# A change to a kernel

A Trainium2 kernel in raw Bass. Each change is traced through the code before it is run; then its result is given, and at the end why.

## The inputs

From the reference program:

~~~python
D_MODEL = 1024
BATCH = 1
SEQ = 256
DEPTH = 2
D_A = 512
CONV_WIDTH = 3
H_B = 4
DK_B = 128
DV_B = 128
D_BK = H_B * DK_B
D_BV = H_B * DV_B
HGRN_CHUNK = 16
G_C = 4
GC_CH = 128
D_C = G_C * GC_CH
SGU_CHUNK = 128
D_FF = 2816
N_EXPERTS = 8
TOP_K = 2
D_FF_EXPERT = 2816
N_DENSE = (DEPTH + 1) // 2
N_MOE = DEPTH // 2
N_IN = 3 * D_A + 2 * D_BK + 2 * D_BV + 2 * D_C + 3 * D_MODEL
EPS = 1e-6
LB_FLOOR = 1e-30
kernel_name = "hybrid_conv_hgrn2_gmlp_moe_adaln"
_drawn_inputs = setup_inputs
def setup_inputs(seed: int = 0) -> dict:
    key = jax.random.key(seed)
    ks = jax.random.split(key, 32)
    f32 = jnp.float32
    def nrm(k, shape, scale):
        return jax.random.normal(k, shape, f32) * scale
    return {
        "x": nrm(ks[0], (BATCH, SEQ, D_MODEL), 1.0),
        "c": nrm(ks[1], (BATCH, D_MODEL), 1.0),
        "ada_w": nrm(ks[2], (DEPTH, D_MODEL, 6 * D_MODEL), D_MODEL ** -0.5),
        "ada_b": nrm(ks[3], (DEPTH, 6 * D_MODEL), 0.02),
        "norm_mix_w": 1.0 + nrm(ks[4], (DEPTH, D_MODEL), 0.02),
        "norm_ffn_w": 1.0 + nrm(ks[5], (DEPTH, D_MODEL), 0.02),
        "w_in": nrm(ks[6], (DEPTH, D_MODEL, N_IN), D_MODEL ** -0.5),
        "conv_w": nrm(ks[7], (DEPTH, CONV_WIDTH, D_A), CONV_WIDTH ** -0.5),
        "hgrn_lb_logits": nrm(ks[8], (DEPTH, D_BK), 0.5),
        "hgrn_norm_w": 1.0 + nrm(ks[9], (DEPTH, D_BV), 0.02),
        "sgu_norm_w": 1.0 + nrm(ks[10], (DEPTH, D_C), 0.02),
        "sgu_w": nrm(ks[11], (DEPTH, G_C, SGU_CHUNK, SGU_CHUNK), SGU_CHUNK ** -0.5),
        "sgu_b": 1.0 + nrm(ks[12], (DEPTH, G_C, SGU_CHUNK), 0.1),
        "w_br_a": nrm(ks[13], (DEPTH, D_A, D_MODEL), D_A ** -0.5),
        "w_br_b": nrm(ks[14], (DEPTH, D_BV, D_MODEL), D_BV ** -0.5),
        "w_br_c": nrm(ks[15], (DEPTH, D_C, D_MODEL), D_C ** -0.5),
        "w_o": nrm(ks[16], (DEPTH, D_MODEL, D_MODEL), D_MODEL ** -0.5),
        "ffn_w1": nrm(ks[17], (N_DENSE, D_MODEL, D_FF), D_MODEL ** -0.5),
        "ffn_w3": nrm(ks[18], (N_DENSE, D_MODEL, D_FF), D_MODEL ** -0.5),
        "ffn_w2": nrm(ks[19], (N_DENSE, D_FF, D_MODEL), D_FF ** -0.5),
        "moe_router_w": nrm(ks[20], (N_MOE, D_MODEL, N_EXPERTS), D_MODEL ** -0.5),
        "moe_router_b": nrm(ks[21], (N_MOE, N_EXPERTS), 0.01),
        "moe_w1": nrm(ks[22], (N_MOE, N_EXPERTS, D_MODEL, D_FF_EXPERT), D_MODEL ** -0.5),
        "moe_w3": nrm(ks[23], (N_MOE, N_EXPERTS, D_MODEL, D_FF_EXPERT), D_MODEL ** -0.5),
        "moe_w2": nrm(ks[24], (N_MOE, N_EXPERTS, D_FF_EXPERT, D_MODEL), D_FF_EXPERT ** -0.5),
        "final_norm_w": 1.0 + nrm(ks[25], (D_MODEL,), 0.02),
    }
def setup_inputs(seed=0):
    import zlib
    import numpy as np
    out = dict(_drawn_inputs(seed))
    spreads = {}
    factors = {'hgrn_lb_logits': 3.821,
     'hgrn_norm_w': 14.009,
     'sgu_norm_w': 17.71,
     'moe_router_b': 33.455,
     'final_norm_w': 7.944,
     'norm_ffn_w': 3.29}
    for name, (base, spread) in spreads.items():
        noise = np.random.default_rng([zlib.crc32(name.encode()), seed]).standard_normal(out[name].shape)
        drawn = base * np.exp(spread * noise) if base else spread * noise
        out[name] = __import__('jax').numpy.asarray(drawn.astype(out[name].dtype))
    for name, factor in factors.items():
        out[name] = (out[name] * factor).astype(out[name].dtype)
    return out
~~~

## The kernel

This version passes the check below. Parts that the changes do not touch are left out, as marked.

~~~python
from contextlib import ExitStack
import concourse.bass as bass
from concourse import mybir
P = 128
F32 = mybir.dt.float32
F32R = mybir.dt.float32r
I32 = mybir.dt.int32
U32 = mybir.dt.uint32
U8 = mybir.dt.uint8
ALU = mybir.AluOpType
ACT = mybir.ActivationFunctionType
AX_X = mybir.AxisListType.X
T = 256
TT = T // P
D = 1024
KD = D // P
HB = 4
FF = 2816
NF = FF // P
NE = 8
DEPTH = 2
# ... lines 22 to 36 left out
BRANCHES = ["a", "c", "b"]
ADA_B, LB_ROW, NA_ROWS = 0, 96, 104
NMIX, NFFN, CONV, HNW, SNW, NB_ROWS = 0, 16, 32, 56, 64, 72
PIECE = 1024
GROUPS = [list(range(4 * g, min(4 * g + 4, NF))) for g in range(-(-NF // 4))]
HID_PIECES = [8 if len(g) == 4 else 4 for g in GROUPS]
HID = sum(HID_PIECES)
NPC = HID + NF
RAW = 11
SPL = 6
AHEAD = SPL - 1
assert NPC % RAW == 0 and NPC % SPL == 0 and NPC % 3 == 0
NADA = 6 * DEPTH
START = [(s, h, p) for h in range(2) for s in (1, 0) for p in range(4)]
DIRECT = [(1, 0, 2), (0, 0, 2)]
PRODUCTS = [piece for piece in START if piece not in DIRECT]
START_GROUPS = HEAD_GROUPS[:2]
START_UNITS = [(0, g, j) for g in START_GROUPS for j in range(2)]
ADA_ORDER = [0, 1, 2, 3, 4, 5, 6, 7, 11, 8, 9, 10]
FFN_ADA = [5, 6, 7]
# ... lines 57 to 63 stand in the diff
assert sum(FFN_TAKE) == KD * len(FFN_ADA)
FFN_SUMS = {next(p for p in range(NF // 2) if sum(FFN_TAKE[:p + 1]) >= KD * (n + 1)) + 1: s
            for n, s in enumerate(FFN_ADA)}
G_END = [sum(HID_PIECES[:g + 1]) for g in range(len(GROUPS))]
G_W1 = [G_END[g] - HID_PIECES[g] // 2 for g in range(len(GROUPS))]
GATHER_AT = HID + 8
LAST_TURN = 2
def unit_plan():
    plan = [("c", "D")] + [(("x", j), "A") for j in range(4)] + [(("vec", 0), "A")]
    for l in range(DEPTH):
        for g in HEAD_GROUPS:
            plan += [((l, g, j), "A" if g in ("f", "ab", "ac", "i", "u") else "D") for j in range(2)]
            if l == 0 and g == "q":
                plan += [(("wt", 0), "D"), (("wt", 1), "D")]
        for b in BRANCHES:
            plan += [((l, "gate" + b, j), "A") for j in range(4)]
            plan += [((l, "y" + b, j), "D") for j in range(4)]
        plan += [((l, "wo", j), "D") for j in range(4)]
        if l == 0:
            plan += [(("ffn", j), "D") for j in range(NF)] + [(("mod", s), "D") for s in DOWN_ADA]
    plan += [("logits", "D"), ("rank", "D")]
    plan += [(("htok", j), "A") for j in range(4)] + [(("xtok", j), "A") for j in range(4)]
    plan += [(("g2", j), "A") for j in range(2)]
    return plan
def event_plan():
    plan = []
    for l in range(DEPTH):
        if l == 0:
            plan += [((0, "norm1"), "A"), (("half", 0), "D"), (("half", 1), "D")]
        else:
# ... lines 94 to 101 stand in the diff
    plan += [("gather0", "tokens")]
    return plan
UNITS = unit_plan()
EVENTS = event_plan()
UNIT_AT = {k: n for n, (k, _) in enumerate(UNITS)}
EVENT_AT = {k: n for n, (k, _) in enumerate(EVENTS)}
def unit_signals():
    used = direct = 0
    signal = {}
    for key, _ in UNITS:
        kind = key[1] if len(key) == 3 and isinstance(key, tuple) else key[0]
        if kind in START_GROUPS and key[0] == 0:
            used += 1
            signal[key] = ("used", used, used)
        elif kind in ("i", "v", "ffn"):
            used += 4 if key[-1] % 2 == 0 else 0
            signal[key] = ("used", used, used)
        elif kind in HEAD_GROUPS or kind in ("gatea", "gateb", "gatec", "wo", "ya", "yb", "yc"):
            used += 1 if kind[0] == "y" else 2
# ... lines 121 to 129 stand in the diff
def dense_pieces():
    sections = iter(ADA_ORDER)
    out = []
    def section():
        s = next(sections)
        return [(("ada", k), "ada_w", s // 6, k * P, (s % 6) * D, PIECE) for k in range(KD)]
    section(), section()
    for h in range(2):
        for piece in START:
            s, half, p = piece
            if half == h:
                kind = ("mod", DIRECT.index(piece)) if piece in DIRECT else ("start", PRODUCTS.index(piece))
                out.append((kind, "ada_w", 0, 2 * p * P, s * D + 512 * h, 512))
        if h:
            out += [("split", "w_in", 0, h * 512, COLS[g] + 256 * j, 256) for g in START_GROUPS for j in range(2)]
    for l in range(DEPTH):
# ... lines 146 to 160 left out
        for b in BRANCHES:
            gates = [("split", "w_in", l, q * 512, GATE0[b] + 256 * j, 256) for j in range(4) for q in range(2)]
            ada = section() if b != BRANCHES[0] else []
            for q, gate in enumerate(gates):
                out += [gate] + ada[q:q + 1]
            out += [("split", "w_br_" + b, l, 0, 256 * j, 256) for j in range(4)]
        out += [("split", "w_o", l, q * 512, 256 * j, 256) for j in range(4) for q in range(2)]
        if l == 0:
            ada = sum((section() for _ in FFN_ADA), [])
            for pair in range(NF // 2):
                out += [("split", w, 0, q * 512, 256 * pair, 256) for w in ("ffn_w1", "ffn_w3") for q in range(2)]
                out += ada[:FFN_TAKE[pair]]
                ada = ada[FFN_TAKE[pair]:]
            assert not ada
            ada = sum((section() for _ in DOWN_ADA), [])
            for f in range(NF):
                out += [("split", "ffn_w2", 0, f * P, 0, PIECE)] + ada[:DOWN_TAKE[f]]
                ada = ada[DOWN_TAKE[f]:]
    assert next(sections, None) is None
# ... lines 180 to 182 left out
SPLIT_POS = [pos for pos, p in enumerate(PIECES) if p[0] == "split"]
ADA_POS = [pos for pos, p in enumerate(PIECES) if p[0][0] in ("ada", "start")]
MOD_POS = [pos for pos, p in enumerate(PIECES) if p[0][0] == "mod"]
# ... lines 186 to 188 left out
ADA_DONE = {s: START_ADA + KD * n for n, s in enumerate(s for s in ADA_ORDER if s != 1)}
ZERO_AT = {SPLIT_POS[NSPLIT - 4 * (3 * len(BRANCHES) + 2) + 8 + 2 * n]: b for n, b in enumerate(ZERO_BLOCKS)}
FFN_END = SIGNAL["ffn", NF - 1][2]
assert len(SPLIT_POS) == NSPLIT and len(ADA_POS) == NADA * KD - len(DIRECT)
def emptied(plan, upto, who):
    return sum(1 for _, w in plan[:upto + 1] if w == who)
def program(nc, x, c, ada_w, ada_b, norm_mix_w, norm_ffn_w, w_in, conv_w, lb_logits, hgrn_norm_w,
# ... lines 196 to 198 left out
    with ExitStack() as ctx:
# ... lines 200 to 207 left out
        raw = sb("raw", [P, RAW, PIECE])
# ... lines 209 to 213 left out
        hidE = sb("hidE", [P, 2, NF, CAP], F32R)
        xE = sb("xE", [P, 2, KD, CAP], F32R)
        sb("spare", [P, max(3 * KD * T - 2 * (NF + KD) * CAP, 0) + 2])
        adacc = sb("adacc", [P, D])
        xT = sb("xT", [P, KD, T])
        sig = sb("sig", [P, 4, 512])
        with ExitStack() as ffn:
            hid_hi = ffn.enter_context(nc.sbuf_tensor("hid_hi", [P, NF + 2, T], F32R))
            hid_16 = ffn.enter_context(nc.sbuf_tensor("hid_16", [P, 16, T], F32R))
        work = sb("work", [P, 10, 1024])
# ... lines 224 to 228 left out
        mod = sb("mod", [P, DEPTH, 48])
        wm = sb("wm", [P, DEPTH, 2, KD])
        cact = sb("cact", [P, KD])
        lbs = sb("lbs", [P, DEPTH, 3, HB])
        ident = sb("ident", [P, P])
        ones = sb("ones", [P, P])
# ... lines 235 to 258 left out
        FB, KB, QB, GB, QT, KT, ITOK, AB, AC, AH = (work[:, j, :] for j in range(10))
        VTOK, UB, GS, YB, OSQ, OSD = AB, AC, KB, FB, KT, QT
        hid_lo = [hid_16[:, f, :] for f in range(16)] \
            + [yS[:, f // HB, f % HB, :] for f in range(NF - 16)]
# ... lines 263 to 267 left out
        def whole(n):
            return work[:, (0, 1, 2, 6)[n], :]
        htok = work[:, 0:2, :]
        oacc = work[:, 4:6, :]
        ye = work[:, 6, :]
        scf = sc[:, :, :, :].rearrange("p a b c -> p (a b c)")
# ... lines 274 to 279 stand in the diff
        fwbc = adacc[:, :]
        xrow1 = work[:, 9, :]
        yg = work[:, 0:4, :]
        xrows = nc.dram_tensor("token_rows", (XROWS, D), F32, kind="Internal").ap()
        yrows = nc.dram_tensor("expert_rows", (YROWS, D), F32, kind="Internal").ap()
        s_small = sem("small_loaded")
        s_x = sem("x_loaded")
        s_more = sem("later_small_loaded")
        s_fw = sem("finalw_loaded")
# ... lines 289 to 295 left out
        s_afree = sem("ada_products")
# ... lines 297 to 309 left out
        s_ev = sem("event_ready")
        s_eA = sem("act_event_emptied")
        s_eD = sem("dve_event_emptied")
# ... lines 313 to 348 left out
        s_raw = [sem(f"piece{i}_loaded") for i in range(RAW)]
# ... lines 350 to 382 left out
        def _(sp):
# ... lines 384 to 389 left out
            def released(pos):
                use = PIECES[pos][0]
                if use == "split":
                    sp.wait_ge(s_lo, ordinal[pos] + 1)
                elif use[0] in ("ada", "start"):
                    sp.wait_ge(s_afree, ada_n[pos] + 1)
                else:
                    sp.wait_ge(s_mpc, use[1] + 1)
            for pos, (_, name, l, row, col, cols) in enumerate(PIECES):
# ... lines 399 to 402 left out
                sp.dma_start(raw[:, pos % RAW, :].rearrange("p (k n) -> p k n", k=k), src) \
                    .then_inc(s_raw[pos % RAW], 16)
# ... lines 405 to 428 left out
            def load_piece(n, k, src):
                slot = (RAW0 + n) % RAW
                sp.dma_start(raw[:, slot, :].rearrange("p (k n) -> p k n", k=k), src).then_inc(s_raw[slot], 16)
            def first_pieces(i, e):
                for n, (k, src) in enumerate(item_sources(e)[:RAW]):
                    sp.lower_ap(src)
                    sp.wait_ge(s_lo, (i - 1) * NPC + (NSPLIT + NPC - RAW + n + 1))
                    load_piece(n, k, src)
            def other_pieces(i, e):
                for n, (k, src) in list(enumerate(item_sources(e)))[RAW:]:
                    sp.lower_ap(src)
                    sp.wait_ge(s_lo, i * NPC + (NSPLIT + n - RAW + 1))
                    load_piece(n, k, src)
            for n, (k, src) in enumerate(item_sources(0)[:RAW]):
                released(RAW0 - RAW + n)
# ... lines 444 to 460 left out
        def _(pool):
# ... lines 462 to 467 left out
            pool.memset(ones[:, :], 1.0).then_inc(s_const, 1)
# ... lines 469 to 485 left out
            pool.wait_ge(s_ev, EVENT_AT[(0, "o")] + 1)
            pool.memset(sc[:, :, :, :], 0.0).then_inc(s_sc, 1)
            pool.wait_ge(s_ev, EVENT_AT["down1"] + 1)
            pool.memset(work[:, 4:6, :], 0.0).then_inc(s_cleared, 1)
            pool.wait_ge(s_ev, EVENT_AT[(1, "o")] + 1)
            pool.memset(sc[:, :, :, :], 0.0).then_inc(s_zero, 1)
            pool.wait_ge(s_zero, 1)
# ... lines 493 to 499 stand in the diff
            for k in range(2):
                for tt in range(TT):
                    pool.indirect_dma_start(xrows, bass.IndirectOffsetOnAxis(rowi[:, 0, 2 * k + tt:2 * k + tt + 1], 0),
                                            htok[:, tt, :], None).then_inc(s_xst, 16)
            pool.wait_ge(s_xst, 64)
# ... lines 505 to 515 left out
            pool.tensor_tensor(stored[:, :], ones[:, 0:1], ones[:, 0:1], ALU.add).then_inc(s_allst, 1)
# ... lines 517 to 523 left out
        def _(pe):
            units, events, pieces = [0], [0], [0]
            def open_unit(key):
                n = units[0]
                assert UNITS[n][0] == key, (key, UNITS[n])
                if n >= 4:
                    who = UNITS[n - 4][1]
                    pe.wait_ge(s_uA if who == "A" else s_uD, emptied(UNITS, n - 4, who))
                units[0] += 1
                return psU[n % 4]
            def open_event(key):
                n = events[0]
                assert EVENTS[n][0] == key, (key, EVENTS[n])
                if n >= 2:
                    who = EVENTS[n - 2][1]
                    pe.wait_ge(s_eA if who == "A" else s_eD, emptied(EVENTS, n - 2, who))
                events[0] += 1
                return psA[2 * (n % 2)], psA[2 * (n % 2) + 1]
            def mm(o, a, b, start, stop):
                return pe.matmul(o, a, b, start=start, stop=stop, skip_group_check=True)
# ... lines 544 to 549 left out
            def tile(o, w, k, cols, first, end, x=None):
                for wp, hp in PASSES:
                    last = mm(o, w[wp][:, cols:cols + P], (x or hS)[:, hp, k, :], first and (wp, hp) == PASSES[0],
                              end and (wp, hp) == PASSES[-1])
                return last
            def project(key, chunk=None):
                for j in range(2):
                    bank = open_unit(key(j))
# ... lines 558 to 567 left out
            def project_rows(key):
                banks = [open_unit(key(tt)) for tt in range(TT)]
                for q in range(4):
                    w = next_split()
                    for tt in range(TT):
                        for kk in range(2):
                            for wp, hp in ((0, 0), (1, 0), (0, 1)):
                                last = mm(banks[tt][:, :], hS[:, hp, 2 * q + kk, tt * P:(tt + 1) * P],
# ... lines 576 to 580 left out
            def stat_pair(bank, count, j):
                pe.wait_ge(s_sq, 4 * (count - 2) + j + 1)
                for k in range(2):
                    last = mm(bank[:, 0:T], ones[:, :], sig[:, j, k * T:(k + 1) * T], j == 0 and k == 0,
                              j == 3 and k == 1)
                if j == 3:
                    last.then_inc(s_ev, 1)
                return last
# ... lines 589 to 599 stand in the diff
                pos = MOD_POS[n]
                bank = psA[2 * (EVENT_AT["half", h] % 2) + 1 - s]
                pe.wait_ge(s_uD, emptied(UNITS, UNIT_AT["c"], "D"))
                pe.wait_ge(s_raw[pos % RAW], 16 * (pos // RAW + 1))
                for kk in range(2):
                    for m in range(4):
                        last = mm(bank[:, m:m + 1], raw[:, pos % RAW, (4 * kk + m) * P:(4 * kk + m + 1) * P],
                                  cact[:, 2 * p + kk:2 * p + kk + 1], kk == 0 and m == 0, False)
                last.then_inc(s_mpc, 1)
            def half_section(s, h):
                acc = ada1 if s else adacc
                bank = psA[2 * (EVENT_AT["half", h] % 2) + 1 - s]
                first = (s, h) not in [piece[:2] for piece in DIRECT]
                pe.wait_ge(s_afree, max(i for i, piece in enumerate(PRODUCTS) if piece[:2] == (s, h)) + 1)
                for m in range(4):
                    last = mm(bank[:, m:m + 1], acc[:, (4 * h + m) * P:(4 * h + m + 1) * P], ones[:, 0:1],
                              first, m == 3)
                    first = False
                last.then_inc(s_half if s else s_ev, 1)
            def row_factors(bank):
                pe.wait_ge(s_rdiag, 1)
                for tt in range(TT):
                    last = mm(bank[:, tt * P:(tt + 1) * P], factor[:, tt, :], ident[:, :], tt == 0, tt == TT - 1)
                last.then_inc(s_ev, 1)
            def start_units():
                keys = [(0, g, j) for g in START_GROUPS for j in range(2)]
                banks = []
                for n, key in enumerate(keys):
                    banks.append(open_unit(key))
                    pe.wait_ge(s_whole[n], 16)
                    for m in range(2):
                        for k in range(4):
                            if n == 0 and m == 0 and k % 2 == 0:
                                pe.wait_ge(s_hf, k // 2 + 1)
                            mm(banks[n][:, m * T:(m + 1) * T], whole(n)[:, k * 256 + m * P:k * 256 + (m + 1) * P],
                               merged[:, k, :], m == 0 and k == 0, False)
                    if n == 2:
                        open_event(("half", 1))
# ... lines 638 to 647 left out
            def level(l, j):
# ... lines 649 to 652 left out
                banks = open_event((l, "lev", j))
                ks, qs = (KB, QB) if j == 0 else (KT, QT)
                for tt in range(TT if j < NLEV - 1 else 1):
                    for h in range(HB):
                        s0 = h * T + tt * P
                        t0 = s0 if j < NLEV - 1 else h * T + P
                        last = mm(banks[tt][:, h * P:(h + 1) * P], ks[:, s0:s0 + P], qs[:, t0:t0 + P], True, True)
                last.then_inc(s_ev, 1)
            def sgu_mix(l):
# ... lines 662 to 668 left out
                last.then_inc(s_ev, 1)
            def attend(l):
                pe.wait_ge(s_eD, emptied(EVENTS, EVENT_AT[(l, "lev", NLEV - 1)], "D"))
                pe.wait_ge(s_uA, emptied(UNITS, UNIT_AT[(l, "i", 1)], "A"))
                banks = open_event((l, "o"))
                for h in range(HB):
# ... lines 675 to 677 left out
                    mm(o[:, col:col + P], v0, sc[:, 0, h, :], True, True)
                    mm(o[:, col + P:col + T], v0, sc[:, 2, h, :], True, False)
                    last = mm(o[:, col + P:col + T], v1, sc[:, 1, h, :], False, True)
                last.then_inc(s_ev, 1)
            def head_stat(l):
                pe.wait_ge(s_osq, l + 1)
                banks = open_event((l, "ostat"))
                for j in range(2):
                    last = mm(banks[j][:, :], ones[:, :], OSQ[:, j * 512:(j + 1) * 512], True, True)
                last.then_inc(s_ev, 1)
            def mixer(l):
                if l == 0:
                    bank, _ = open_event((0, "norm1"))
                    open_event(("half", 0))
# ... lines 692 to 718 left out
                for n, b in enumerate(BRANCHES):
                    for gg in range(2):
                        for _ in project(lambda j: (l, "gate" + b, 2 * gg + j)):
                            pass
                    for j in range(4):
                        bank = open_unit((l, "y" + b, j))
                        if j == 0:
                            pe.wait_ge(s_yl, 3 * l + n + 1)
                        w = next_split()
                        for m in range(2):
                            for k in range(4):
# ... lines 730 to 741 stand in the diff
                    for q in range(2):
                        w = next_split()
                        for m in range(2):
                            for kk in range(4):
                                if j == 0 and m == 0:
                                    chunk_m(4 * q + kk)
                                last = tile(bank[:, m * T:(m + 1) * T], w, 4 * q + kk, kk * 256 + m * P,
# ... lines 749 to 755 stand in the diff
                    for which in range(2):
                        for q in range(2):
                            w = next_split()
                            for m in range(2):
                                for kk in range(4):
# ... lines 761 to 766 left out
                    if pair in FFN_SUMS:
                        ada_sum(FFN_SUMS[pair])
                for key in ("down0", "down1"):
                    banks = open_event(key)
# ... lines 771 to 774 left out
                def down(f, w, ms):
                    for m in ms:
                        for wp, hp in PASSES:
                            last = mm(four[m // 2][:, (m % 2) * T:(m % 2 + 1) * T], w[wp][:, m * P:(m + 1) * P],
                                      hid_lo[f] if hp else hid_hi[:, f, :], f == 0 and m % 2 == 0 and (wp, hp) == (0, 0),
                                      f == NF - 1 and (wp, hp) == PASSES[-1])
                    return last
                for f in range(BANKWISE):
# ... lines 783 to 790 stand in the diff
                    if j == 3:
                        stat, _ = open_event((1, "norm1"))
                        stat_pair(stat, 3, 0)
                    for f, w in zip(range(BANKWISE, NF), ws):
                        if j == 3:
                            down(f, w, (6,))
                            last = down(f, w, (7,))
                            last.then_inc(s_used if f < NF - 1 else s_ev, 1)
                        else:
                            last = down(f, w, (2 * j, 2 * j + 1))
                    if j < 3:
                        last.then_inc(s_dn if j % 2 == 0 else s_ev, 1)
# ... lines 803 to 808 stand in the diff
                    bank = open_unit(("wt", l))
                    for g in range(HB):
                        last = pe.transpose(bank[:, g * P:(g + 1) * P], wrow[:, l, g, :], ident[:, :])
                    last.then_inc(s_unit, 1)
            pe.wait_ge(s_const, 2)
            pe.wait_ge(s_c, 16)
            pe.transpose(open_unit("c")[:, 0:KD], stackC[0:KD, :], ident[0:KD, 0:KD]).then_inc(s_unit, 1)
            pe.wait_ge(s_x, 16)
            for j in range(4):
                bank = open_unit(("x", j))
# ... lines 819 to 824 left out
            bank = open_unit(("vec", 0))
# ... lines 826 to 831 left out
            bank = open_unit("logits")
            for tt in range(TT):
                for k in range(KD):
                    if tt == 0:
                        pe.wait_ge(s_hh, 3 * KD // 2 + k // 2 + 1)
                    last = mm(bank[:, tt * NE:(tt + 1) * NE], merged[:, k, tt * P:(tt + 1) * P], rtw[:, k, :],
# ... lines 838 to 840 left out
            bank = open_unit("rank")
            mm(bank[:, 0:NE], tri[:, :], route[:, 0, 0:NE], True, True)
            mm(bank[:, NE:2 * NE], ones[:, :], route[:, 0, 0:NE], True, False)
            mm(bank[:, NE:2 * NE], tri[:, :], route[:, 0, NE:2 * NE], False, True)
            mm(bank[:, 2 * NE:3 * NE], ones[:, :], route[:, 0, 0:NE], True, False)
            mm(bank[:, 2 * NE:3 * NE], ones[:, :], route[:, 0, NE:2 * NE], False, True).then_inc(s_unit, 1)
            for key, src in (("htok", merged), ("xtok", xT)):
                for j in range(4):
                    bank = open_unit((key, j))
# ... lines 850 to 855 left out
            for j in range(2):
                bank = open_unit(("g2", j))
                for m in range(4):
                    last = mm(bank[:, m * P:(m + 1) * P], g2col[:, (4 * j + m) * P:(4 * j + m + 1) * P], ident[:, :], True, True)
                last.then_inc(s_unit, 1)
            def gather(banks):
                for m in range(KD):
                    for tt in range(TT):
                        last = mm(banks[m // 4][:, (m % 4) * CAP:(m % 4 + 1) * CAP], htok[:, tt, m * P:(m + 1) * P],
# ... lines 865 to 880 left out
            pe.wait_ge(s_uA, emptied(UNITS, UNIT_AT[("htok", 3)], "A"))
            gather(open_event("gather0")).then_inc(s_ev, 1)
            assert (units[0], events[0], pieces[0]) == (len(UNITS), len(EVENTS), NSPLIT)
            pe.wait_ge(s_uA, emptied(UNITS, len(UNITS), "A"))
# ... lines 885 to 940 left out
        def _(act):
# ... lines 942 to 947 left out
            def high_parts(upto):
                for n in range(split_now[0], min(upto, NSPLIT)):
                    pos = SPLIT_POS[n]
                    act.wait_ge(s_raw[pos % RAW], 16 * (pos // RAW + 1))
                    if n >= SPL:
                        act.wait_ge(s_used, n - SPL + 1)
                    copy(split[:, n % SPL, 0, :], raw[:, pos % RAW, :]).then_inc(s_hi, 1)
                split_now[0] = max(split_now[0], min(upto, NSPLIT))
            def unit(key):
                kind, count, used = SIGNAL[key]
# ... lines 958 to 964 left out
                act.wait_ge(s_used if kind == "used" else s_unit, count)
                return psU[UNIT_AT[key] % 4]
            def event(key):
                n = EVENT_AT[key]
                act.wait_ge(s_ev, n + 1)
# ... lines 970 to 977 left out
            act.activation(cact[:, :], unit("c")[:, 0:KD], ACT.Sigmoid).then_inc(s_cact, 1)
# ... lines 979 to 988 left out
            def start_norm():
                std(vst[:, 2:4], vst[:, 0:2], D).then_inc(s_rms, 1)
                bank, _ = event((0, "norm1"))
                copy(rstd[:, :], bank[:, 0:T]).then_inc(s_eA, 1)
                for h in range(2):
                    high_parts(h)
                    act.wait_ge(s_eD, emptied(EVENTS, EVENT_AT["half", h], "D"))
# ... lines 996 to 1006 left out
            def norm(l, second):
                used = SIGNAL[l, "wo", 3][2] if second else FFN_END + NF if l else 0
# ... lines 1009 to 1011 left out
                for j in range(4):
# ... lines 1013 to 1017 left out
                    elif l:
                        act.wait_ge(s_eD, emptied(EVENTS, EVENT_AT[f"down{j // 2}"], "D"))
                    act.activation(sig[:, j, :], xT[:, 2 * j:2 * j + 2, :].rearrange("p a b -> p (a b)"),
                                   ACT.Square).then_inc(s_sq, 1)
                bank, _ = event((l, "norm2" if second else "norm1"))
                std(rstd[:, :], bank[:, 0:T], D).then_inc(s_eA, 1)
                high_parts(used + (SPL if second else 4))
                for k in range(KD):
                    act.wait_ge(s_xr, KD * (2 * l + second) + k + 1)
# ... lines 1027 to 1034 left out
            def mixer(l):
# ... lines 1036 to 1039 left out
                for g in HEAD_GROUPS:
                    for j in range(2):
# ... lines 1042 to 1044 left out
                        if g == "f":
                            act.activation(half(FB, j), bank[:, :], ACT.Sigmoid)
                            act.activation(half(KB, j), bank[:, :], ACT.Sigmoid, scale=-1.0).then_inc(s_uA, 1)
# ... lines 1048 to 1096 left out
            def item_high(i, n):
                pos = RAW0 + n
                act.wait_ge(s_raw[pos % RAW], i * (16 * NPC // RAW) + 16 * (pos // RAW + 1))
                act.wait_ge(s_used, i * NPC + (USED0 + n - SPL + 1))
                copy(split[:, (NSPLIT + n) % SPL, 0, :], raw[:, pos % RAW, :]).then_inc(s_hi, 1)
# ... lines 1102 to 1105 left out
            act.activation(prob[:, 2:4], cur[:, 0:2], ACT.Sigmoid, scale=-1.0).then_inc(s_prob, 1)
# ... lines 1107 to 1145 left out
            for tt in range(TT):
                act.wait_ge(s_add, 2 * tt + 2)
                act.activation(work[:, 8 + tt, :], oacc[:, tt, :], ACT.Square, accum_out=vst[:, tt:tt + 1]).then_inc(s_a, 1)
# ... lines 1149 to 1152 left out
        def _(dve):
# ... lines 1154 to 1160 left out
            def low_parts(upto):
                for n in range(split_now[0], min(upto, NSPLIT)):
                    dve.wait_ge(s_hi, n + 1)
                    TTN(split[:, n % SPL, 1, :], raw[:, SPLIT_POS[n] % RAW, :],
                        split[:, n % SPL, 0, :].bitcast(F32), ALU.subtract).then_inc(s_lo, 1)
                split_now[0] = max(split_now[0], min(upto, NSPLIT))
            def unit(key):
                kind, count, used = SIGNAL[key]
                upto = used + (2 if key in START_UNITS else AHEAD - 1)
                if used:
                    low_parts(upto)
                dve.wait_ge(s_used if kind == "used" else s_unit, count)
# ... lines 1173 to 1177 left out
            def event(key):
                n = EVENT_AT[key]
                dve.wait_ge(s_ev, n + 1)
                return psA[2 * (n % 2)], psA[2 * (n % 2) + 1]
            TTN, TS, STT = dve.tensor_tensor, dve.tensor_scalar, dve.scalar_tensor_tensor
            BV = NA_ROWS
            link(dve.memset(eps[:, :], EPS))
            link(dve.memset(work[:, 4:6, :], 0.0))
            link(dve.memset(items[:, :], 0.0))
            dve.wait_ge(s_const, 9)
            xor = work[:, 0, 0:P].bitcast(I32)
            above = work[:, 1, 0:P]
# ... lines 1190 to 1192 left out
            for j in range(8):
                link(STT(work[:, 2, j * P:(j + 1) * P], xor, float(2 ** j), above, ALU.is_ge, ALU.mult))
            link(dve.tensor_copy(masks[:, 0, :], ident[:, :]))
            settle()
            for j in range(1, 8):
                a = work[:, 2, (j - 1) * P:j * P]
                ins = TTN(masks[:, j, :], a, work[:, 2, j * P:(j + 1) * P], ALU.subtract)
# ... lines 1200 to 1203 left out
            TTN(cact[:, :], cact[:, :], unit("c")[:, 0:KD], ALU.mult).then_inc(s_uD, 1)
# ... lines 1205 to 1207 left out
            def lower_bounds():
                dve.wait_ge(s_cact, 2)
                dve.wait_ge(s_rows, 1)
                link(TS(lbs[:, 1, 0, :], lbs[:, 1, 0, :], 0.0, 1.0, ALU.max, ALU.min))
                settle()
                link(TS(lbs[:, 1, 1, :], lbs[:, 1, 0, :], -1.0, 1.0, ALU.mult, ALU.add))
                link(TS(lbs[:, 1, 2, :], lbs[:, 1, 0, :], LB_FLOOR, None, ALU.max))
                settle()
            def product(s, k):
# ... lines 1217 to 1232 stand in the diff
                bank = unit(("mod", s)) if unit_sum else event(("ada", s))[0]
                dst = mod[:, l, 8 * part:8 * part + 8]
                TTN(dst, bank[:, 0:KD], vecs[:, ADA_B + 8 * s:ADA_B + 8 * s + 8],
                    ALU.add).then_inc(s_uD if unit_sum else s_eD, 1)
                if part in (1, 4):
                    second = part // 4
                    if unit_sum:
                        unit_done(("mod", s))
                    else:
                        dve.wait_ge(s_eD, emptied(EVENTS, EVENT_AT[("ada", s)], "D"))
                    w = BV + (NFFN if second else NMIX) + KD * l
                    STT(wm[:, l, second, :], dst, 1.0, vecs[:, w:w + KD], ALU.add, ALU.mult).then_inc(s_mod, 1)
            def sum_squares(l):
                dve.wait_ge(s_sq, 8 * l + 2)
                link(TTN(sig[:, 0, :], sig[:, 0, :], sig[:, 1, :], ALU.add))
                dve.wait_ge(s_sq, 8 * l + 3)
                settle()
                link(TTN(sig[:, 0, :], sig[:, 0, :], sig[:, 2, :], ALU.add))
                settle()
                TTN(sig[:, 0, 0:T], sig[:, 0, 0:T], sig[:, 0, T:2 * T], ALU.add).then_inc(s_sqsum, 1)
# ... lines 1253 to 1260 stand in the diff
                    STT(merged[:, k, :], xT[:, k, :], wm[:, l, second, k:k + 1], rstd[:, :], ALU.mult,
                        ALU.mult).then_inc(s_xr, 1)
                    if k in (3, 5, 7) and (l, second) != (1, 1):
                        norm_low(l, second, k - 3)
                if (l, second) != (1, 1):
                    norm_low(l, second, KD - 2)
            def start_products(ns):
                for n in ns:
                    s, h, p = PRODUCTS[n]
                    pos = ADA_POS[n]
                    acc = (ada1 if s else adacc[:, :])[:, 512 * h:512 * (h + 1)]
                    dve.wait_ge(s_raw[pos % RAW], 16 * (pos // RAW + 1))
                    for kk in range(2):
                        src, by = raw[:, pos % RAW, 512 * kk:512 * (kk + 1)], cact[:, 2 * p + kk:2 * p + kk + 1]
                        if (p, kk) == (0, 0):
                            link(TS(acc, src, by, None, ALU.mult))
                        elif kk == 0:
                            dve.wait_ge(s_afree, n)
                            link(STT(acc, src, by, acc, ALU.mult, ALU.add))
                        else:
                            settle()
                            STT(acc, src, by, acc, ALU.mult, ALU.add).then_inc(s_afree, 1)
            def modulate_half(s, h):
                if s:
                    dve.wait_ge(s_half, h + 1)
                    bank = psA[2 * (EVENT_AT["half", h] % 2)]
                else:
                    bank = event(("half", h))[1]
                dst = mod[:, 0, 8 * s + 4 * h:8 * s + 4 * h + 4]
                TTN(dst, bank[:, 0:4], vecs[:, ADA_B + 8 * s + 4 * h:ADA_B + 8 * s + 4 * h + 4], ALU.add).then_inc(s_v if s else s_eD, 1)
                if s:
# ... lines 1292 to 1294 left out
                    STT(wm[:, 0, 0, 4 * h:4 * h + 4], dst, 1.0, vecs[:, w:w + 4], ALU.add, ALU.mult).then_inc(s_mod, 1)
            def start_chunks(h):
                dve.wait_ge(s_mod, h + 1)
                for k in range(4 * h, 4 * h + 4):
                    STT(merged[:, k, :], xT[:, k, :], wm[:, 0, 0, k:k + 1], rstd[:, :], ALU.mult,
                        ALU.mult).then_inc(s_xr, 1)
            def start_norm():
# ... lines 1302 to 1309 left out
                link(TS(factor[:, 0, :], ones[:, :], vst[:, 4:5], None, ALU.mult))
                settle()
                TS(factor[:, 1, :], ones[:, :], vst[:, 5:6], None, ALU.mult).then_inc(s_rdiag, 1)
                start_products([5])
                modulate_half(1, 0)
                dve.wait_ge(s_eA, emptied(EVENTS, EVENT_AT[(0, "norm1")], "A"))
# ... lines 1316 to 1330 left out
            def norm_low(l, second, first):
                dve.wait_ge(s_hh, 4 * (2 * l + second) + first // 2 + 1)
                dve.wait_ge(s_xr, KD * (2 * l + second) + first + 2)
                for k in (first, first + 1):
                    sh = 24 * second + k
                    ins = STT(hS[:, 1, k, :], merged[:, k, :], mod[:, l, sh:sh + 1], hS[:, 0, k, :].bitcast(F32),
                              ALU.add, ALU.subtract)
# ... lines 1338 to 1343 left out
            def prepare(l, j):
                h = 2 ** (j - 1)
                F, G, q, k, qt, kt = (b.rearrange("p (n c h) -> p n c h", c=2, h=h) for b in (FB, GB, QB, KB, QT, KT))
                if j > 1:
                    dve.wait_ge(s_ev, EVENT_AT[(l, "lev", j - 1)] + 1)
# ... lines 1349 to 1366 left out
            def keep_scores(l, j):
# ... lines 1368 to 1370 left out
                else:
                    dve.wait_ge(s_eD, emptied(EVENTS, EVENT_AT[(l, "lev", j - 1)], "D"))
# ... lines 1373 to 1383 left out
            SIG0 = [0, 4 + NF]
            def turn_gating():
                for l in range(DEPTH):
                    bank = unit(("wt", l))
                    for g in range(HB):
                        ins = TTN(wT[:, l, g, :], bank[:, g * P:(g + 1) * P], tri[:, :], ALU.mult)
                    ins.then_inc(s_uD, 1)
# ... lines 1391 to 1396 stand in the diff
                    start_norm()
                    low_parts(4)
                settle()
                link(dve.memset(GB, 1.0))
                for h in range(HB):
                    if h % 2 == 0:
                        lows_beside((l, "f", h // 2))
                    dve.wait_ge(s_uA, emptied(UNITS, UNIT_AT[(l, "f", h // 2)], "A"))
                    o = slice(h * T, (h + 1) * T)
                    link(TS(FB[:, o], FB[:, o], lbs[:, l, 1, h:h + 1], lbs[:, l, 2, h:h + 1], ALU.mult, ALU.add))
                    link(TS(KB[:, o], KB[:, o], lbs[:, l, 1, h:h + 1], None, ALU.mult))
# ... lines 1408 to 1420 left out
                for j in range(2):
                    bank = unit((l, "ah", j))
                    dve.wait_ge(s_uA, emptied(UNITS, UNIT_AT[(l, "ac", j)], "A"))
# ... lines 1424 to 1429 left out
                for cc in range(4):
                    link(TS(y[:, cc, :], z[:, cc, :], vecs[:, cw + cc:cw + cc + 1], None, ALU.mult))
                for back in (1, 2):
                    settle()
                    for cc in range(4):
                        w = cw + 4 * back + cc
                        link(STT(y[:, cc, back:T], z[:, cc, 0:T - back], vecs[:, w:w + 1], y[:, cc, back:T],
                                 ALU.mult, ALU.add))
# ... lines 1438 to 1445 left out
                for j in range(2):
# ... lines 1447 to 1452 left out
                    TS(half(VTOK, j), bank[:, :], vst[:, 4 + j:5 + j], None, ALU.mult).then_inc(s_uD, 1)
# ... lines 1454 to 1466 left out
                dve.wait_ge(s_eD, emptied(EVENTS, EVENT_AT[(l, "sgu")], "D"))
                dve.wait_ge(s_uA, emptied(UNITS, UNIT_AT[(l, "u", 1)], "A"))
# ... lines 1469 to 1478 left out
                dve.wait_ge(s_eA, emptied(EVENTS, EVENT_AT[(l, "ostat")], "A"))
# ... lines 1480 to 1487 left out
                dve.wait_ge(s_eD, emptied(EVENTS, EVENT_AT[(l, "o")], "D"))
                unit_done((l, "g", 1))
                for h in range(HB):
                    w = BV + HNW + HB * l + h
                    o = slice(h * T, (h + 1) * T)
                    ins = STT(YB[:, o], YB[:, o], vecs[:, w:w + 1], GS[:, o], ALU.mult, ALU.mult)
# ... lines 1494 to 1505 left out
                for n, b in enumerate(BRANCHES):
# ... lines 1507 to 1510 left out
                    for j in range(4):
                        bank = unit((l, "y" + b, j))
                        dve.wait_ge(s_uA, emptied(UNITS, UNIT_AT[(l, "gate" + b, j)], "A"))
# ... lines 1514 to 1516 left out
                        else:
                            TTN(sig[:, j, :], sig[:, j, :], bank[:, :], ALU.mult).then_inc(s_uD, 1)
                            unit_done((l, "y" + b, j))
                            if n == 2:
                                dve.wait_ge(s_mg, 8 * l + j + 1)
                            TTN(m, m, sig[:, j, :], ALU.add).then_inc(s_mg, 1)
                            if n == 2 and j:
# ... lines 1524 to 1532 stand in the diff
                    for m in range(2):
                        ch = 2 * j + m
                        ins = STT(xT[:, ch, :], bank[:, m * T:(m + 1) * T], mod[:, l, 16 + ch:17 + ch], xT[:, ch, :],
                                  ALU.mult, ALU.add)
                        if m:
# ... lines 1538 to 1550 left out
            for f in range(NF):
                bank = unit(("ffn", f))
                if f == NF - 2:
                    modulate(FFN_ADA[-1])
# ... lines 1555 to 1558 left out
                if f % 2:
                    pair = f // 2
                    for _ in range(FFN_TAKE[pair]):
                        if done % KD == 0 and done:
                            modulate(FFN_ADA[done // KD - 1])
                        product(FFN_ADA[done // KD], done % KD)
                        done += 1
            ffn_low(NF - 1)
            done = 0
            for f in range(NF):
                low_parts(FFN_END + f + 1)
# ... lines 1570 to 1576 stand in the diff
                for m in range(4):
                    if m == 0:
                        dve.wait_ge(s_dn, e + 1)
                        banks = [psA[2 * (EVENT_AT[f"down{e}"] % 2) + b] for b in range(2)]
                    elif m == 2:
                        event(f"down{e}")
                    ch = 4 * e + m
                    ins = STT(xT[:, ch, :], banks[m // 2][:, (m % 2) * T:(m % 2 + 1) * T],
                              mod[:, 0, 40 + ch:41 + ch], xT[:, ch, :], ALU.mult, ALU.add)
# ... lines 1586 to 1593 left out
            dve.wait_ge(s_eD, emptied(EVENTS, EVENT_AT["down1"], "D"))
            mixer(1)
            def item_low(i, n):
                dve.wait_ge(s_hi, i * NPC + (NSPLIT + n + 1))
                slot = (NSPLIT + n) % SPL
                TTN(split[:, slot, 1, :], raw[:, (RAW0 + n) % RAW, :], split[:, slot, 0, :].bitcast(F32),
                    ALU.subtract).then_inc(s_lo, 1)
            for ch in range(KD):
                ins = TS(g2col[:, ch * P:(ch + 1) * P], ones[:, :], mod[:, 1, 40 + ch:41 + ch], None, ALU.mult)
# ... lines 1603 to 1610 left out
            TTN(pair(LG), bank[:, 0:2 * NE].rearrange("p (t e) -> p t e", t=TT),
                rtb[:, :].rearrange("p (a e) -> p a e", a=1).to_broadcast([P, TT, NE]), ALU.add).then_inc(s_uD, 1)
# ... lines 1613 to 1622 left out
            for tt in range(TT):
                for row, k in ((ONE, 0), (TWO, 1)):
                    link(TS(route[:, row, tt * NE:(tt + 1) * NE], iota8,
                            route[:, IDX, tt * NE + k:tt * NE + k + 1], None, ALU.is_equal))
            settle()
            TTN(route[:, SEL, :], route[:, ONE, :], route[:, TWO, :], ALU.add).then_inc(s_rt, 1)
# ... lines 1629 to 1705 left out
            def last_gates(tt):
# ... lines 1707 to 1711 left out
                TTN(sel[:, 1, tt, :], sel[:, 1, tt, :], sel[:, 0, tt, :], ALU.add).then_inc(s_lastg, 1)
# ... lines 1713 to 1722 left out
            dve.wait_ge(s_uA, emptied(UNITS, len(UNITS), "A"))
# ... lines 1724 to 1775 left out
            for j in range(4):
                dve.wait_ge(s_sct, j + 1)
                o = oacc[:, j // 2, (j % 2) * 512:(j % 2 + 1) * 512]
                TTN(o, o, psU[j][:, :], ALU.add).then_inc(s_add, 1)
# ... lines 1780 to 1804 left out
~~~

## The check

Each version is built for the chip and then run in the instruction-level simulator with its race detector on. The run must end, and the outputs must be finite and agree with the reference within bounds. A version can fail by a data race, a semaphore race, a deadlock, NaN or inf, wrong values, a read of memory that it has not written, or a refusal by the build. The simulator fills memory that was never written with NaN and refuses most reads of bytes that still belong to an earlier tile.

## Change 1, to the kernel above

~~~diff
--- before.py
+++ after.py
@@ -57,7 +57,6 @@
 DOWN_ADA = [11]
 LAST_ROWS = 3
 BANKWISE = NF - LAST_ROWS
-MOD_AT = 18
 DOWN_TAKE = [int(f % 2 == 0 and f < 2 * KD) for f in range(NF)]
 assert sum(DOWN_TAKE) == KD * len(DOWN_ADA)
 FFN_TAKE = [3, 3, 2] * 3 + [0, 0]
@@ -94,8 +93,8 @@
             plan += [((1, "norm1"), "A")]
         plan += [((l, "lev", j), "D") for j in range(NLEV)]
         plan += [((l, "sgu"), "D"), ((l, "o"), "D"), ((l, "ostat"), "A")]
-        plan += [(("ada", 6 * l + s), "D") for s in (2, 3, 4)]
-        plan += [((l, "norm2"), "A")]
+        plan += [(("ada", 6 * l + s), "D") for s in (2, 4)]
+        plan += [((l, "norm2"), "A"), (("ada", 6 * l + 3), "D")]
         if l == 0:
             plan += [(("ada", s), "D") for s in FFN_ADA]
             plan += [("down0", "D"), ("down1", "D")]
@@ -121,9 +120,8 @@
             signal[key] = ("used", used, used)
         else:
             direct += 1
-            used += MOD_AT if kind == "mod" else 0
+            used += NF if kind == "mod" else 0
             signal[key] = ("direct", direct, used)
-            used += NF - MOD_AT if kind == "mod" else 0
     return signal, used
 SIGNAL, NSPLIT = unit_signals()
 USED0 = NSPLIT
@@ -274,6 +272,7 @@
         gwT = scf[:, 0:T]
         sel = scf[:, 2 * T:2 * T + 4 * CAP].rearrange("p (a t s) -> p a t s", a=2, t=TT)
         ada1 = work[:, 9, :]
+        scale_acc = work[:, 3, :]
         factor = work[:, 3, 0:T].rearrange("p (t m) -> p t m", t=TT)
         g2bc = work[:, 7, :]
         g2col = work[:, 8, :]
@@ -493,7 +492,7 @@
             pool.wait_ge(s_fill, 16 * len(ZERO_BLOCKS))
             pool.dma_start(yrows[YROWS - 1:YROWS, :], scf[0:1, 0:D]).then_inc(s_yst, 16)
             pool.memset(stored[:, :], 0.0).then_inc(s_ye, 1)
-            pool.wait_ge(s_ev, EVENT_AT[("ada", 10)] + 1)
+            pool.wait_ge(s_ev, EVENT_AT[("ada", 9)] + 1)
             pool.dma_start(fwbc, final_norm_w.rearrange("(a d) -> a d", a=1).to_broadcast([P, D])).then_inc(s_fw, 16)
             pool.wait_ge(s_idx, 1)
             pool.wait_ge(s_uA, emptied(UNITS, UNIT_AT[("htok", 3)], "A"))
@@ -589,11 +588,13 @@
             def stat_sum(bank, l):
                 pe.wait_ge(s_sqsum, l + 1)
                 mm(bank[:, 0:T], ones[:, :], sig[:, 0, 0:T], True, False)
-            def ada_sum(s):
+            def ada_sum(s, bank=None):
                 pe.wait_ge(s_afree, ADA_DONE[s])
-                bank = open_unit(("mod", s)) if s in DOWN_ADA else open_event(("ada", s))[0]
+                if bank is None:
+                    bank = open_unit(("mod", s)) if s in DOWN_ADA else open_event(("ada", s))[0]
+                acc = scale_acc if s % 6 == 4 else adacc
                 for k in range(KD):
-                    last = mm(bank[:, k:k + 1], adacc[:, k * P:(k + 1) * P], ones[:, 0:1], True, True)
+                    last = mm(bank[:, k:k + 1], acc[:, k * P:(k + 1) * P], ones[:, 0:1], True, True)
                 last.then_inc(s_unit if s in DOWN_ADA else s_ev, 1)
             def direct_piece(n):
                 s, h, p = DIRECT[n]
@@ -730,12 +731,12 @@
                                 last = tile(bank[:, m * T:(m + 1) * T], w, k, k * 256 + m * P,
                                             m == 0 and k == 0, k == 3, yS)
                         last.then_inc(s_used, 1)
-                    if n < 2:
-                        ada_sum(6 * l + 2 + n)
+                    if n == 0:
+                        ada_sum(6 * l + 2)
                 def chunk_m(k):
                     if k % 2 == 0:
                         pe.wait_ge(s_ml, 4 * l + k // 2 + 1)
-                ada_sum(6 * l + 4)
+                scale, _ = open_event(("ada", 6 * l + 4))
                 stat, _ = open_event((l, "norm2"))
                 for j in range(4):
                     bank = open_unit((l, "wo", j))
@@ -749,7 +750,9 @@
                                             q == 0 and m == 0 and kk == 0, q == 1 and kk == 3)
                         last.then_inc(s_used, 1)
                 stat_sum(stat, l)
+                ada_sum(6 * l + 4, scale)
                 stat_pair(stat, 2 * l + 2, 3)
+                ada_sum(6 * l + 3)
             def dense_ffn():
                 for pair in range(NF // 2):
                     banks = [open_unit(("ffn", 2 * pair + m)) for m in range(2)]
@@ -783,8 +786,6 @@
                     pe.wait_ge(s_flo, f + 1)
                     w = next_split()
                     down(f, w, range(KD)).then_inc(s_used, 1)
-                    if f == MOD_AT - 1:
-                        ada_sum(DOWN_ADA[0])
                 pe.wait_ge(s_flo, NF)
                 ws = [next_split() for _ in range(BANKWISE, NF)]
                 for j in range(4):
@@ -803,6 +804,7 @@
                 stat_pair(stat, 3, 1).then_inc(s_used, 1)
                 for jj in range(2, 4):
                     stat_pair(stat, 3, jj)
+                ada_sum(DOWN_ADA[0])
             def turn_gating():
                 pe.wait_ge(s_more, 16 * len(more_small))
                 for l in range(DEPTH):
@@ -1217,16 +1219,17 @@
                 n = ADA_DONE[s] - KD + k
                 pos = ADA_POS[n]
                 dve.wait_ge(s_raw[pos % RAW], 16 * (pos // RAW + 1))
+                acc = scale_acc if s % 6 == 4 else adacc[:, :]
                 if k == 0:
-                    if s > 1:
-                        last = [t for t in ADA_ORDER if t != 1]
+                    if s > 1 and s % 6 != 4:
+                        last = [t for t in ADA_ORDER if t != 1 and t % 6 != 4]
                         last = last[last.index(s) - 1]
                         dve.wait_ge(*((s_unit, SIGNAL["mod", last][1]) if last in DOWN_ADA else
                                       (s_ev, EVENT_AT[("ada", last) if last else ("half", 1)] + 1)))
-                    TS(adacc[:, :], raw[:, pos % RAW, :], cact[:, 0:1], None, ALU.mult).then_inc(s_afree, 1)
+                    TS(acc, raw[:, pos % RAW, :], cact[:, 0:1], None, ALU.mult).then_inc(s_afree, 1)
                 else:
                     dve.wait_ge(s_afree, n)
-                    STT(adacc[:, :], raw[:, pos % RAW, :], cact[:, k:k + 1], adacc[:, :], ALU.mult, ALU.add).then_inc(s_afree, 1)
+                    STT(acc, raw[:, pos % RAW, :], cact[:, k:k + 1], acc, ALU.mult, ALU.add).then_inc(s_afree, 1)
             def modulate(s):
                 l, part = s // 6, s % 6
                 unit_sum = s in DOWN_ADA
@@ -1253,8 +1256,11 @@
             def norm(l, second):
                 if second:
                     low_parts(SIGNAL[l, "wo", 3][2] + AHEAD)
+                    modulate(6 * l + 4)
                 dve.wait_ge(s_eA, emptied(EVENTS, EVENT_AT[(l, "norm2" if second else "norm1")], "A"))
                 link(dve.reciprocal(rstd[:, :], rstd[:, :]))
+                if second:
+                    modulate(6 * l + 3)
                 dve.wait_ge(s_mod, 2 * l + 2 + second)
                 settle()
                 for k in range(KD):
@@ -1391,6 +1397,7 @@
             def mixer(l):
                 if l:
                     norm(l, 0)
+                    modulate(DOWN_ADA[0])
                     for k in range(4):
                         product(6 * l + 2, k)
                 else:
@@ -1524,9 +1531,8 @@
                                 merged_low(j - 1)
                             if n == 2 and j == 3:
                                 merged_low(3)
-                    if n < 2:
-                        modulate(6 * l + 2 + n)
-                modulate(6 * l + 4)
+                    if n == 0:
+                        modulate(6 * l + 2)
                 dve.wait_ge(s_eD, emptied(EVENTS, EVENT_AT[("ada", 6 * l + 2)], "D"))
                 for j in range(4):
                     bank = unit((l, "wo", j))
@@ -1570,7 +1576,6 @@
                 for _ in range(DOWN_TAKE[f]):
                     product(DOWN_ADA[0], done)
                     done += 1
-            modulate(DOWN_ADA[0])
             dve.wait_ge(s_eD, emptied(EVENTS, EVENT_AT[("ada", 5)], "D"))
             low_parts(FFN_END + NF + SPL - LAST_ROWS)
             for e in range(2):
~~~

### Trace

1. Hunks in order.
- `MOD_AT` is deleted.
- `event_plan` reorders to ada 6l+2, ada 6l+4, norm2, ada 6l+3. The psA pairs follow.
- `unit_signals` puts all NF of `used` ahead of "mod".
- `scale_acc = work[:, 3, :]` is new and shares bytes with `GB` and `factor`.
- The pool's `fwbc` load waits on ada 9 instead of ada 10.
- `ada_sum` takes an optional bank and chooses its accumulator.
- PE `mixer` opens the scale event early, sums it after `stat_sum`, and sums 6l+3 last.
- The mod sum (section 11) moves from f == 17 to after the last `stat_pair`.
- `product` chooses its accumulator and drops 4 and 10 from the reuse chain.
- DVE `norm`, `mixer` and the down loop move their `modulate` calls.

2. Event order on PE for l=0: `ada_sum(2)` at n == 0, `scale, _ = open_event(("ada", 4))`, `open_event((0, "norm2"))`, and after the wo loop `open_event(("ada", 3))`. This matches the plan, so the assert in `open_event` holds. The `s_ev` increments come in this order: `ada_sum(4, scale)`, then `stat_pair(..., 3)` (norm2), then `ada_sum(3)`. That equals the plan order, so each `EVENT_AT + 1` count names the right event.

3. Banks. Calling ada 2 event n, ada 4 is n+1, norm2 n+2 and ada 3 n+3. Norm2 uses ada 2's pair and waits for its D emptying, done by `modulate(2)` at n == 0. Ada 3 uses ada 4's pair and waits for `modulate(4)`. Ada 5 then waits for norm2's A emptying, given by `std(rstd...).then_inc(s_eA, 1)`. Could `ada_sum(4, scale)` clear the bits of the open `stat` group? The Trainium skill's PSUM page limits a first-matmul clear to the one 2 KiB bank and the quadrants written. `scale` and `stat` lie in different pairs, so the partial stays intact.

4. Do `s_eD` counts stay in order? DVE runs `modulate(2)`, then in `norm` `modulate(4)`, then `modulate(3)`, then 5, 6, 7. That is the D order of the plan. Inside `modulate(4)`, `emptied(EVENTS, EVENT_AT[("ada", s)], "D")` counts up to ada 4 alone, and its own TTN supplies the last increment. `s_mod` is 2 after the halves, 3 after section 4, 4 after 7 and 5 after 10. `2 * l + 2 + second` asks 3, 4 and 5 in turn.

5. Is there a cycle around norm2? DVE waits for ada 4. PE gives it after wo, `stat_sum` (`s_sqsum`) and ADA_DONE[4]. All products of 4 must precede wo, as `ada_sum(6 * l + 4)` stood there before. The old `norm` waited for norm2, whose PE side needed `s_sqsum`, so the squares are summed before `norm`. PE then runs `stat_pair 3`, which needs only ACT squares, and ACT empties norm2. PE's ada 3 needs `modulate(4)`, already issued. DVE passes `s_eA`, issues the reciprocal and waits for ada 3. Nothing points back.

6. The shift mod[:, l, 24..31] now comes from `modulate(3)` just before its use. Formerly the `s_eD` wait inside `modulate(4)` also covered section 3; that cover is gone. Is the read in `norm_low` (`mod[:, l, sh:sh + 1]`) a stale same-engine read? The Trainium skill's Vector page says the DRAIN does not make such a read safe without a semaphore. `norm_low` first does `dve.wait_ge(s_xr, KD * (2 * l + second) + first + 2)`. Those increments come from the merged STTs, issued after the TTN of `modulate(3)` on the strict FIFO engine, at their completion. The passing code orders groups by a last increment likewise (`ins.then_inc(s_uD, 1)` after four TTNs). ACT's read is behind `act.wait_ge(s_xr, ...)`, also after the TTN. For (1,1) `norm_low` is skipped and only the ACT wait matters. The hazard is covered.

7. The scale `wm` is written in `modulate(4)` with `.then_inc(s_mod, 1)`, and `dve.wait_ge(s_mod, ...)` precedes the STTs. The reciprocal is linked and `settle()` still stands between it and the STTs.

8. `scale_acc` bytes. ADA_ORDER with one section at each of branches c and b implies section 4 in branch b (8 pieces); the call itself is left out. GB is last used in the levels' `prepare` on DVE, before attend; PE `level` reads KB/KT/QB/QT only. At branch b, DVE has passed the emptying of `(l, "o")`. YB, GS, OSQ and OSD are slots 0, 1, 5 and 4, UB slot 8 and VTOK slot 7, none slot 3. Layer 1's `memset(GB, 1.0)` comes after `modulate(4)` has seen PE's event, so PE's read is finished. For l=1, PE's read of section 10 precedes the router units on PE itself, and DVE `norm` waits for it before producing `merged`; slot-3 users such as `yg` come later. `factor` is read by PE at the start only.

9. `product` chain. Section 4, k=0 writes slot 3 with no wait for an earlier sum; k=1 waits `s_afree >= n`, its predecessor. The list without 1, 4 and 10 is 0, 2, 3, 5, 6, 7, 11, 8, 9. Section 3 waits for ada 2; section 5 waits for ada 3, which is after `ada_sum(3)` has read `adacc`; 8 waits for the mod unit; 9 waits for ada 8. Section 2 gets `last` 0 and so waits for ("half", 1). Does `adacc` hold section 3 until its late sum? Section 4 no longer touches it, and section 5 starts in the FFN. Yes.

10. `fwbc` overwrites `adacc` after ada 9's event, now the last event of layer 1 before gather0. Section 9 is the last reader of `adacc`; 10 sits in slot 3. Ordered.

11. The mod unit. `used` is FFN_END+22 and `direct` keeps its order. On PE it opens after the FFN units and before layer 1's `f`; n-4 is ("ffn", 18). It uses psU, while down and the stat use psA. DVE calls `modulate(11)` after `norm(1, 0)`, so `unit` runs `low_parts(FFN_END + 22 + 4)`. ACT's `norm` has done `high_parts(used + 4)`, the same bound. The last of these (n = FFN_END+25) needs `s_used` >= FFN_END+20. Down gives 19 plus 2 from the bankwise rows and 1 from `stat_pair(stat, 3, 1)`, 22 in all. Met.

12. Does PE block on the mod bank? The fourth unit after mod waits for mod's D emptying. Apart from the mod sum itself and the split pieces of step 11, `modulate(11)` needs only `norm(1, 0)`, fed by the stat that precedes the mod sum. Its `s_uD` increment follows the FFN's and precedes layer 1's D units. `product(8, 0)` then waits for `s_unit` of mod, already seen. mod[:, 1, 40..47] is first read for `g2col`, after many semaphore waits in layer 1.

13. gather0: n-2 is now norm2 (A) and n-1 is ada 9 (D), emptied before `merged` is formed. The event total and parity are unchanged. Operands are legal: `scale_acc` is a [128, 1024] fp32 SBUF view, as `adacc` is, and no space is added.

14. Weighing. No fault was found. The riskiest new access is the shift read right after `modulate(3)`, closed by the `s_xr` waits; next is slot 3, closed by the event wait in `modulate(4)`. Left-out lines around the product calls could still hide another use of slot 3. The forecast is that the version passes.

Verdict before the run: it passes the check (chance of passing: 86 in 100).

### Result

The version passed the check.

## Why change 1 passed

A near version failed with a data race:

~~~text
RaceCondition: Single-core race (core 0)
READ(adacc) without proper synchronization with prior op WRITE(adacc) that updates finalw_loaded to 16, but this READ only waited on finalw_loaded >= 0. The prior op is SDMA packets on SWDGE queue 0 (qPoolDynamic) engines 0,1,2,3,4,5,6,7,8,9,10,11,12,13,14,15 (#1 on engine 0).
Prior Instruction I-1818 :  PL DMACopy wait:S[event_ready]>=39 out=[dt.float32@adacc_set:[[1024, 128], [1, 1024]]] in=[dt.float32@in_final_norm_w_dram_set:[[0, 128], [1, 1024]]] queue=qPoolDynamic mode=Copy oob_is_err=True cce_op=AluOpType.bypass single_packet=False ant_dge_precooked=False  update:S[finalw_loaded]+=16
[cut]
~~~

From that version to this one:

~~~diff
--- before.py
+++ after.py
@@ -493,5 +493,5 @@
             pool.dma_start(yrows[YROWS - 1:YROWS, :], scf[0:1, 0:D]).then_inc(s_yst, 16)
             pool.memset(stored[:, :], 0.0).then_inc(s_ye, 1)
-            pool.wait_ge(s_ev, EVENT_AT[("ada", 10)] + 1)
+            pool.wait_ge(s_ev, EVENT_AT[("ada", 9)] + 1)
             pool.dma_start(fwbc, final_norm_w.rearrange("(a d) -> a d", a=1).to_broadcast([P, D])).then_inc(s_fw, 16)
             pool.wait_ge(s_idx, 1)
~~~

The place most easily broken was the Pool load of `fwbc`, which is a view of `adacc` (`fwbc = adacc[:, :]`). The change reverses the order of the last two sums. For l=1, `event_plan` now gives ada 8, ada 10, norm2, ada 9, and section 10 accumulates in `scale_acc`, so the last reader of `adacc` is PE's `ada_sum(9)`.

The line that keeps it right is `pool.wait_ge(s_ev, EVENT_AT[("ada", 9)] + 1)`. Its increment sits on the last matmul of that sum.

The near version waited on ada 10, which fires two events earlier. Its message shows the `DMACopy` behind `S[event_ready]>=39` writing `adacc`, and a READ with no wait on `finalw_loaded`. The message does not print the reading instruction. The code points to PE's matmuls of `ada_sum(9)`: the event of ada 10 already implies `s_afree >= ADA_DONE[10]`, and ADA_ORDER puts section 9 first, so DVE's products of 9 are over.

In the kernel before the change the wait on ada 10 was right, because ada 10 came after ada 9 and summed `adacc` itself. The deciding rule is from the code and the message: the load may start only after the event of the last reader of `adacc`.

The trace in hindsight. Step 10 decided it: "Section 9 is the last reader of `adacc`; 10 sits in slot 3". 

The recounts hold. In step 11 the last split needs `s_used` at FFN_END+20, against 19+2+1 = 22 given. Step 3's pairs and step 9's chain agree with the code.

Step 8 rested partly on left-out lines, for the section calls and for uses of `GB` inside `prepare`. The pass settles that doubt for the simulator, and also the shift read of step 6. Neither has been run on a chip.

To carry over. When a change reorders sums or moves one to another accumulator, find again the last reader of every buffer that is later reused under another name, and check that the overwriting DMA waits on that reader's event.
